# A change to a kernel

A Trainium2 kernel in raw Bass. Each change is traced through the code before it is run; then its result is given, and at the end why.

## The inputs

From the reference program:

~~~python
D_MODEL = 1024
BATCH = 1
SEQ = 256
DEPTH = 2
MLA_HEADS = 8
MLA_NOPE = 64
MLA_ROPE = 32
MLA_V = 64
Q_LORA = 384
KV_LORA = 256
ROPE_BASE = 10000.0
DSA_HEADS = 8
DSA_DIM = 64
IDX_HEADS = 8
IDX_DIM = 32
TOPK_MAX = 256
D_MIX = MLA_HEADS * MLA_V + DSA_HEADS * DSA_DIM
N_EXPERTS = 16
N_GROUPS = 4
EXPERTS_PER_GROUP = N_EXPERTS // N_GROUPS
TOP_K_EXPERTS = 2
GROUP_SCORE_K = 2
D_FF_EXPERT = 512
ALPHA = (2.0 * DEPTH) ** 0.25
BETA = (8.0 * DEPTH) ** -0.25
Q_BLOCK = 128
LN_EPS = 1e-5
RMS_EPS = 1e-6
SPLIT_SIZES = (Q_LORA, KV_LORA, MLA_ROPE, DSA_HEADS * DSA_DIM, DSA_DIM, DSA_DIM,
               IDX_HEADS * IDX_DIM, IDX_DIM, IDX_HEADS)
SPLIT_POINTS = tuple(int(v) for v in np.cumsum(SPLIT_SIZES)[:-1])
IN_COLS = int(sum(SPLIT_SIZES))
DSA_V_START = int(sum(SPLIT_SIZES[:5]))
N_A_LAYERS = DEPTH // 2
N_B_LAYERS = DEPTH - N_A_LAYERS
HG_HEADS = 8
HG_DIM = D_MODEL // HG_HEADS
HG_CHUNK = 32
SW_Q_HEADS = 16
SW_KV_HEADS = 4
SW_WINDOW = 128
REL_BUCKETS = 32
def setup_inputs(seed=0):
    out = dict(first_inputs(seed))
    for name, value in second_inputs(seed + 1).items():
        if name != "x":
            out[name + "_2"] = value
    return out
def setup_inputs(seed=0):
    import zlib
    import numpy as np
    out = dict(_drawn_inputs(seed))
    spreads = {}
    factors = {'q_norm_g': 8.0,
     'kv_norm_g': 8.0,
     'router_bias': 3.987,
     'hgrn_lb_logits_2': 4.801,
     'hgrn_gnorm_w_2': 30.892,
     'swa_sinks_2': 24.175,
     'rel_bias_2': 4.093,
     'ffn_conv_b_2': 8.0}
    for name, (base, spread) in spreads.items():
        noise = np.random.default_rng([zlib.crc32(name.encode()), seed]).standard_normal(out[name].shape)
        drawn = base * np.exp(spread * noise) if base else spread * noise
        out[name] = __import__('jax').numpy.asarray(drawn.astype(out[name].dtype))
    for name, factor in factors.items():
        out[name] = (out[name] * factor).astype(out[name].dtype)
    return out
~~~

## The kernel

This version passes the check below. Parts that the changes do not touch are left out, as marked.

~~~python
from contextlib import ExitStack
import numpy as np
import concourse.bass as bass
from concourse import mybir
from concourse.alu_op_type import AluOpType as ALU
F32 = mybir.dt.float32
F32R = mybir.dt.float32r
I32 = mybir.dt.int32
U32 = mybir.dt.uint32
ACT = mybir.ActivationFunctionType
AX = mybir.AxisListType
P = 128
T = 256
NT = T // P
D = 1024
KD = D // P
DEPTH = 2
ALPHA = (2.0 * DEPTH) ** 0.25
LN_EPS, RMS_EPS = 1e-5, 1e-6
NEG = -1.0e30
PICKED = -3.0e38
Q_LORA, KV_LORA, ROPE, HEADS, HD, IDX_HEADS, IDX_DIM = 384, 256, 32, 8, 64, 8, 32
NOPE = 64
QK = NOPE + ROPE
# ... lines 25 to 37 left out
KEYS = [P * (t + 1) for t in range(NT)]
K0 = [0, P]
NK = sum(KEYS)
SLOPES = [2.0 ** (-8.0 * (h + 1) / HEADS) for h in range(HEADS)]
E, GROUPS, EPG, FF = 16, 4, 4, 512
CAP = 64
# ... lines 44 to 47 left out
SWQ, SWKV, SWD = 16, 4, 64
# ... lines 49 to 52 left out
STEPS = FFN // 256
# ... lines 54 to 60 left out
        self.place, self.before, self.step, self.turns = place, before, 0, 1
class Ring:
    def __init__(self, size):
        self.size, self.count, self.at = size, [0] * size, 0
        self.open = None
    def take(self, place=None):
        if place is None:
            place = self.at % self.size
# ... lines 69 to 83 left out
def const_arrays():
# ... lines 85 to 89 left out
    ident = np.eye(P, dtype=np.float32)
    before = np.triu(np.ones((P, P), np.float32), 1)
    q = np.arange(P)
    causal = np.zeros((P, NK), np.float32)
    for i in range(NT):
        s = np.arange(KEYS[i])
# ... lines 96 to 102 stand in the diff
    rep[HD:, 1] = rep[:HD, 1]
    pos = np.tile(np.arange(CAP, dtype=np.float32), (P, 1))
    eidx = np.tile(np.arange(E, dtype=np.float32), (P, 1))
    gidx = np.tile(np.repeat(np.arange(GROUPS, dtype=np.float32), EPG), (P, 1))
    s, tt = np.arange(P)[:, None], np.arange(P)[None, :]
# ... lines 108 to 126 left out
def plan():
    ring, banks = Ring(NSLOT), Ring(8)
    W, J, freed, order = {}, {}, {}, []
# ... lines 130 to 133 left out
    def job(*name, bank=None):
        J[name] = banks.take(bank)
# ... lines 136 to 138 left out
        for n, by in (("f1", "ikdk"), ("f2", "ikdk"), ("c", "c"), ("iq", "iq"), ("a", "a"), ("b", "b"), ("d", "d"),
                      ("e", "e"), ("qup0", "q10"), ("qup1", "q11"), ("uk", "kn3"), ("uv", "v1")):
# ... lines 141 to 171 left out
    ring.size, ring.at = RAW_SLOTS, 0
# ... lines 173 to 214 left out
def plan_ffn(load, job, ring, banks, order, l):
# ... lines 216 to 230 left out
    for c in range(2):
        job(l, f"U2{c}", bank=c)
    for i in range(GC // 2):
        load((l, f"Fw{i}"), ("down_used", (l - 2) * (GC // 2 - 1) + i + 1, 0) if i < GC // 2 - 1 else (l, "z11"))
    for n, b in (("00", 4), ("01", 5), ("10", 6), ("11", 7)):
        job(l, "z" + n, bank=b)
# ... lines 237 to 249 stand in the diff
            job(l, y + n)
    for n in ("00", "01", "10", "11"):
        job(l, y + "xT" + n)
def build(nc, io, out):
    W, J, freed, order = plan()
    with ExitStack() as ctx:
        def sb(name, shape, dt=F32):
            return ctx.enter_context(nc.sbuf_tensor(name, shape, dt))
        sems = {}
        def sem(name):
            if name not in sems:
                sems[name] = ctx.enter_context(nc.semaphore(name))
            return sems[name]
# ... lines 263 to 265 left out
        bank = [ctx.enter_context(nc.psum_tensor(f"bank{b}", [P, 512], F32)) for b in range(8)]
# ... lines 267 to 277 left out
        ident = sb("ident", [P, P])
# ... lines 279 to 281 left out
        causal, negdist, before = tables[:, 0:NK], tables[:, NK:2 * NK], tables[:, 2 * NK:2 * NK + P]
# ... lines 283 to 288 left out
        ln_mv = sb("ln_mv", [P, NT, 2])
        ln_std = sb("ln_std", [P, NT])
# ... lines 291 to 296 stand in the diff
        eidx = sb("eidx", [P, E])
        gidx = sb("gidx", [P, E])
# ... lines 299 to 315 left out
        sinks = sb("sinks", [P, 2, SWQ])
        sinkexp = sb("sinkexp", [P, SWQ, NT])
        ARENA = 17450
        arena = sb("arena", [P, ARENA])
        def carve(spec):
            got, at = {}, 0
            for name, *shape in spec:
                n = int(np.prod(shape))
                v = arena[:, at:at + n]
                if len(shape) == 2:
                    v = v.rearrange("p (a b) -> p a b", a=shape[0])
                elif len(shape) == 3:
                    v = v.rearrange("p (a b c) -> p a b c", a=shape[0], b=shape[1])
                got[name] = v
                at += n
            assert at <= ARENA, (at, spec)
            return got
# ... lines 333 to 340 stand in the diff
        C = carve([("Qt", HG_HEADS, T), ("Kt", HG_HEADS, T), ("SX", HG_HEADS, P), ("SA", HG_HEADS, NT * P), ("Pd", HG_HEADS, T), ("Sd", HG_HEADS, T),
                   ("Q", HG_HEADS, T), ("K", HG_HEADS, T), ("V", NT, D)])
        C["mixT"] = C["Qt"]
        C["O"] = C["Q"].rearrange("p h t -> p (h t)").rearrange("p (t n) -> p t n", t=NT)
# ... lines 345 to 353 stand in the diff
            v = u.before + more
            return v if i is None or u.step == 0 else v + i * u.step
        def loaded(eng, name, i=None):
            u = W[name]
            v = 16 * (u.before + 1)
            eng.wait_ge(slot_full[u.place], v if i is None else v + i * (16 * u.step))
            return u
        def reuse(pe, name, i=None):
            u = J[name]
            if u.before > 0:
                pe.wait_ge(bank_free[u.place], at(u, i))
            return bank[u.place]
        def done(ins, name):
            ins.then_inc(bank_full[J[name].place], 1)
        def produced(eng, name, i=None):
            eng.wait_ge(bank_full[J[name].place], at(J[name], i, 1))
            return bank[J[name].place]
        def drained(ins, name):
            ins.then_inc(bank_free[J[name].place], 1)
        def evacuated(eng, name, i=None):
            eng.wait_ge(bank_free[J[name].place], at(J[name], i, 1))
        class Chain:
            def __init__(self, eng, name):
                self.eng, self.sem, self.n, self.base = eng, sem(name), 0, None
            def __call__(self, ins):
                self.n += 1
                ins.then_inc(self.sem, 1)
                self.eng.wait_ge(self.sem, self.n if self.base is None else self.base + self.n)
# ... lines 382 to 388 left out
            return w[:, :, :, :].rearrange("p a k n -> p (a k n)")
# ... lines 390 to 396 stand in the diff
            cols = {"f1": (C_DK, C_IQ), "f2": (C_IK, IN_COLS), "iq": (C_IQ, C_IK), "a": (0, 256), "b": (256, 512),
                    "c": (512, C_DQ), "d": (C_DQ, C_DQ + 256), "e": (C_DQ + 256, C_DK)}
            if l >= DEPTH:
# ... lines 400 to 494 left out
        def _(pool):
            pool.memset(ones[:, :], 1.0).then_inc(sem("pool_set"), 1)
# ... lines 497 to 502 stand in the diff
                pool.dma_start(ln_gb[:, 0, :], g.unsqueeze(0).to_broadcast([P, D])).then_inc(sem("ln_rows"), 16)
                pool.dma_start(ln_gb[:, 1, :], b.unsqueeze(0).to_broadcast([P, D])).then_inc(sem("ln_rows"), 16)
            pool.memset(gscore[:, :, :], NEG).then_inc(sem("pool_set2"), 1)
            pool.dma_start(router[:, :, :], io["router_w"].rearrange("(k p) n -> p k n", p=P)).then_inc(sem("router_in"), 16)
            pool.dma_start(rbias[:, :], io["router_bias"].unsqueeze(0).to_broadcast([P, E])).then_inc(sem("router_in"), 16)
# ... lines 508 to 516 stand in the diff
            pool.dma_start(sinks[:, 0, :], io["swa_sinks_2"].to_broadcast([P, SWQ])).then_inc(sem("sinks_in"), 16)
            pool.wait_ge(sem("ln_done"), 8)
# ... lines 519 to 534 left out
            pool.dma_start(F["band"], io["c_band"]).then_inc(sem("band_in"), 16)
            pool.dma_start(F["rel"][0:NBUCKET, :], io["rel_bias_2"]).then_inc(sem("rel_in"), 16)
            pool.dma_start(F["pick"][0:NBUCKET, :], io["c_pick"]).then_inc(sem("rel_in"), 16)
            def conv_rows(l):
                pool.dma_start(F["cw_rows"][0:88, 0, :], io["ffn_conv_w_2"][l].rearrange("k n -> (k n)").rearrange("(r p) -> r p", p=P)[0:88, :]).then_inc(sem("cw_in"), 16)
                pool.dma_start(F["cw_rows"][0:44, 1, :], io["ffn_conv_w_2"][l].rearrange("k n -> (k n)").rearrange("(r p) -> r p", p=P)[88:132, :]).then_inc(sem("cw_in"), 16)
                pool.dma_start(F["cw_rows"][44:88, 1, :], io["ffn_conv_b_2"][l].rearrange("(r p) -> r p", p=P)).then_inc(sem("cw_in"), 16)
# ... lines 542 to 544 left out
            pool.dma_start(skew, F["bias"].rearrange("p h n -> p (h n)")).then_inc(sem("skew_out"), 16)
            pool.wait_ge(sem("skew_out"), 16)
            for t, o in ((0, P), (1, 0)):
                src = bass.AP(skew.tensor, P - 1 + o, [[SWQ * NK - 1, P], [NK, SWQ], [1, KEYS[t]]])
                pool.dma_start(F["bias"][:, :, K0[t]:K0[t] + KEYS[t]], src).then_inc(sem("skew_in"), 16)
            pool.wait_ge(sem("skew_in"), 32)
            pool.wait_ge(sem("band_in"), 16)
# ... lines 552 to 557 stand in the diff
            link = Chain(act, "act_chain")
            act.dma_start(rep[:, :, :], io["c_rep"]).then_inc(sem("rep_in"), 16)
            for l in range(DEPTH):
# ... lines 561 to 563 left out
            act.dma_start(negdist, io["c_negdist"]).then_inc(sem("masks_in"), 16)
            act.dma_start(rope_cs[:, :, :], io["c_rope"].rearrange("t p n -> p t n")).then_inc(sem("masks_in"), 16)
            act.dma_start(before, io["c_before"]).then_inc(sem("masks_in"), 16)
            def copy(dst, src):
                return nc.scalar.activation(dst, src, ACT.Copy)
            def transposed(l, y):
                for t in range(NT):
                    for g in range(2):
                        b = produced(act, (l, f"{y}xT{t}{g}"))
                        drained(copy(xT[:, 4 * g:4 * g + 4, P * t:P * (t + 1)],
                                     b[:, :].rearrange("p (c n) -> p c n", c=4)), (l, f"{y}xT{t}{g}"))
            def split_slot(l, name, n):
                raw = slot(loaded(act, (l, name)), KD, 256)
                for ab in range(2):
                    copy(w_high[n % 2][:, ab, :, :], raw[:, :, P * ab:P * (ab + 1)]).then_inc(sem("high_ready"), 1)
            def transposed_split(l, y, whole=False):
                for t in range(NT):
                    for g in range(2):
                        b = produced(act, (l, f"{y}xT{t}{g}"))
                        if whole:
                            copy(xT[:, 4 * g:4 * g + 4, P * t:P * (t + 1)], b[:, :].rearrange("p (c n) -> p c n", c=4))
                        copy(x_high[:, 4 * g:4 * g + 4, P * t:P * (t + 1)], b[:, :].rearrange("p (c n) -> p c n", c=4)).then_inc(sem("x_high_ready"), 1)
            def norm_std(k):
# ... lines 587 to 617 stand in the diff
                copy(A["ikdk"][64:64 + ROPE, 0, :], b[64:64 + ROPE, 0:T])
                drained(copy(A["ikdk"][:, 1, :], b[:, T:2 * T]), (l, "ikdk"))
                b = produced(act, (l, "iq"))
                drained(copy(A["iqT"], b[:, :].rearrange("p (c n) -> p c n", c=2)), (l, "iq"))
# ... lines 622 to 627 left out
                drained(copy(A["ikdkT"], b[:, :].rearrange("p (c n) -> p c n", c=2)), (l, "rep"))
# ... lines 629 to 639 left out
                for h in range(IDX_HEADS):
# ... lines 641 to 643 left out
                    drained(nc.scalar.activation(A["relu"][:, h % 2, :], b[:, 0:NK], ACT.Relu, scale=IDX_DIM ** -0.5), (l, f"idx{h}"))
# ... lines 645 to 648 left out
                b = produced(act, (l, "ms"))
                nc.scalar.activation(A["rstd"][:, 0, :], b[:, 0:T], ACT.Sqrt, bias=eps[:, 1:2], scale=1.0 / Q_LORA)
# ... lines 651 to 657 stand in the diff
                        drained(copy(A["q_tok"][:, t, 384 * h:384 * (h + 1)], b[:, 0:384]), (l, f"q{t}{h}"))
                for j in range(4):
                    b = produced(act, (l, f"kn{j}"))
                    drained(copy(A["kT"][0:NOPE, 2 * j:2 * j + 2, :], b[0:NOPE, :].rearrange("p (c n) -> p c n", c=2)), (l, f"kn{j}"))
                for t in range(NT):
                    b = produced(act, (l, f"v{t}"))
                    drained(copy(A["v_tok"][:, t, :], b[:, :]), (l, f"v{t}"))
# ... lines 665 to 671 stand in the diff
                def tokens(i):
                    for g in range(2):
                        b = produced(act, (l, f"G{g}"), i)
                        drained(copy(B["xe"][:, 4 * g:4 * g + 4, :], b[:, :].rearrange("p (c n) -> p c n", c=4)), (l, f"G{g}"))
                def pair(i, last=False):
# ... lines 677 to 681 left out
                    drained(copy(B["actT"], b[:, :].rearrange("p (c n) -> p c n", c=MF)), (l, "A"))
                    for g in range(2):
                        b = produced(act, (l, f"Y{g}"), i)
                        drained(copy(B["y"][:, 512 * g:512 * (g + 1)], b[:, :]), (l, f"Y{g}"))
                tokens(0)
                for q in range(4):
                    b = produced(act, (l, f"sgT{q}"))
                    drained(copy(B["sgT"][:, 2 * q:2 * q + 2, :], b[:, :].rearrange("p (c n) -> p c n", c=2)), (l, f"sgT{q}"))
# ... lines 690 to 692 left out
            def overflow(l):
                n_rounds = more_rounds(act, l)
                with act.If(n_rounds > 0):
                    with act.Fori(0, n_rounds) as r:
                        with act.Fori(0, PAIRS) as p:
# ... lines 698 to 701 left out
                            copy(B["sgp"], bank[6][:, 0:T]).then_inc(over(l, "act"), 1)
                            act.wait_ge(over(l, "pe"), 5 * n + 2)
                            nc.scalar.activation(B["silu"], bank[2][:, :], ACT.Silu).then_inc(over(l, "act"), 1)
                            act.wait_ge(over(l, "pe"), 5 * n + 3)
                            copy(B["actT"], bank[4][:, :].rearrange("p (c n) -> p c n", c=MF)).then_inc(over(l, "act"), 1)
                            act.wait_ge(over(l, "pe"), 5 * n + 4)
# ... lines 708 to 714 stand in the diff
                norm_std(2 * l)
                transposed(l, "y")
# ... lines 717 to 723 left out
            def recurrent():
                names = [f"h{n}{i}" for n in "qf" for i in range(4)]
                def split_rows(n):
                    u = loaded(act, (2, rows_name(n)))
                    for ab in range(2):
                        half = slice(SLOT // 2 * ab, SLOT // 2 * (ab + 1))
                        copy(flat(w_high[n % 2])[:, half], slots[u.place][:, half]).then_inc(sem("high_ready"), 1)
# ... lines 731 to 772 left out
            def feed_forward(l):
# ... lines 774 to 779 left out
                def step(j, i, following):
                    base = (l - 2) * STEPS + (STEPS - 1 if i is None else j)
                    more = 0 if i is None else 2 * i
                    for c in range(2):
# ... lines 784 to 788 left out
                        for ab in range(2):
                            w = F["cws"][:, j % 2, :].rearrange("p (k a c) -> p k a c", k=4, a=2)
                            last = nc.scalar.activation(F["conv"][:, 2 * c + ab, :], b[:, T * ab:T * (ab + 1)], ACT.Identity,
                                                        bias=w[:, 3, ab, c:c + 1], scale=w[:, 2, ab, c:c + 1])
                        last.then_inc(sem("conv_begun"), 1)
                    for c in range(2):
                        act.wait_ge(sem("conv_done"), 2 * base + c + 1 + 2 * more)
                        nc.scalar.activation(F["gate"][:, c, :], F["conv"][:, 2 * c, :], ACT.Silu).then_inc(sem("gate_done"), 1)
# ... lines 797 to 805 left out
            recurrent()
            norm_std(4)
# ... lines 808 to 814 stand in the diff
            names = ["kv0"] + [f"sq{i}" for i in range(4)]
            for n in range(2):
# ... lines 817 to 819 left out
            drained(copy(G["kraw"], b[:, :].rearrange("p (c n) -> p c n", c=2)), (3, "kv0"))
            b = produced(act, (3, "vv"))
            drained(copy(G["v"], b[:, :].rearrange("p (c n) -> p c n", c=2)), (3, "vv"))
            for i in range(SWKV):
                b = produced(act, (3, f"kR{i}"))
                drained(copy(G["kR"][:, i, :], b[:, 0:T]), (3, f"kR{i}"))
            for i in range(4):
# ... lines 827 to 829 left out
                drained(copy(G["qT"][:, 2 * i:2 * i + 2, :], b[:, :].rearrange("p (c n) -> p c n", c=2)), (3, f"sq{i}"))
# ... lines 831 to 836 left out
        def _(dve):
# ... lines 838 to 841 left out
            def norm(k, l, y, from_psum):
                for t in range(NT):
                    for h in range(2):
                        cols = slice(512 * h, 512 * (h + 1))
                        if from_psum:
                            b = produced(dve, (l, f"{y}{t}{h}"))
                            ins = V.scalar_tensor_tensor(res[:, t, cols], x_tok[:, t, cols], ALPHA, b[:, :], ALU.mult, ALU.add)
                            drained(ins, (l, f"{y}{t}{h}"))
# ... lines 850 to 855 left out
                    link(V.scalar_tensor_tensor(res[:, t, :], res[:, t, :], ln_mv[:, t, 0:1], ln_gb[:, 0, :], ALU.subtract, ALU.mult))
                    dve.wait_ge(sem("ln_root"), 2 * k + t + 1)
# ... lines 858 to 889 stand in the diff
                    dve.wait_ge(sem("masks_in"), 64)
                evacuated(dve, (l, "dviw"))
# ... lines 892 to 896 left out
                        last = V.scalar_tensor_tensor(work[:, c], A["relu"][:, h % 2, c], iw[:, t, h:h + 1], prev, ALU.mult, ALU.add)
# ... lines 898 to 901 left out
                V.tensor_tensor(A["qaT"], A["qaT"], A["rstd"][:, 0:1, :].to_broadcast([P, 3, T]), ALU.mult).then_inc(sem("latents"), 1)
                V.tensor_tensor(A["kvaT"], A["kvaT"], A["rstd"][:, 1:2, :].to_broadcast([P, 2, T]), ALU.mult).then_inc(sem("latents"), 1)
# ... lines 904 to 932 left out
                        dve.wait_ge(sem("q_roped"), l + 1)
# ... lines 934 to 959 stand in the diff
                    dve.wait_ge(sem("pool_set2"), 1)
                evacuated(dve, (l, "logit"))
                link(V.tensor_tensor(biased[:, :, :], aff[:, :, :], rbias[:, :].unsqueeze(1).to_broadcast([P, NT, E]), ALU.add))
                v = biased[:, :, :].rearrange("p t (g k) -> p (t g) k", g=GROUPS)
                V.tensor_tensor(pairs2[:, :, 0:3], v[:, :, 0:3], v[:, :, 1:4], ALU.add)
# ... lines 965 to 1026 left out
            def overflow(l):
                n_rounds = more_rounds(dve, l)
                with dve.If(n_rounds > 0):
                    V.tensor_copy(most[:, 2:3], most[:, 0:1]).then_inc(over(l, "added"), 1)
                    with dve.Fori(0, n_rounds) as r:
                        V.tensor_scalar(rank[:, :, :], rank[:, :, :], float(CAP), None, ALU.subtract).then_inc(over(l, "ranked"), 1)
                        with dve.Fori(0, PAIRS) as p:
                            n = r * PAIRS + p
                            dve.wait_ge(over(l, "ranked"), r + 1)
                            two = bass.ds(2 * p, 2)
                            for t in range(NT):
                                last = V.tensor_tensor(B["S"][:, t, 0:P].rearrange("p (e s) -> p e s", e=2),
                                                       rank[:, t, two].unsqueeze(2).to_broadcast([P, 2, CAP]),
                                                       pos[:, :].unsqueeze(1).to_broadcast([P, 2, CAP]), ALU.is_equal)
# ... lines 1041 to 1056 left out
                    V.tensor_copy(most[:, 3:4], most[:, 0:1]).then_inc(over(l, "done"), 1)
# ... lines 1058 to 1148 left out
                    V.tensor_tensor(C["O"][:, t, :], C["O"][:, t, :], res[:, t, :], ALU.mult).then_inc(sem("recur_out"), 1)
                dve.wait_ge(sem("recur_out"), 2)
            def feed_forward(l):
# ... lines 1152 to 1161 left out
                def step(j, i, following):
                    base = (l - 2) * STEPS + (STEPS - 1 if i is None else j)
# ... lines 1164 to 1188 left out
                    for c in range(2):
# ... lines 1190 to 1197 left out
                        V.tensor_tensor(g, F["gate"][:, c, :], F["conv"][:, 2 * c + 1, :], ALU.mult).then_inc(sem("gated"), 1)
# ... lines 1199 to 1212 left out
            link(V.tensor_scalar(sinks[:, 1, :], sinks[:, 0, :], -1.0, None, ALU.mult))
            low_tokens(2, "z", 2)
# ... lines 1215 to 1225 stand in the diff
        @block.tensor
        def _(pe):
            mm = nc.tensor.matmul
# ... lines 1229 to 1232 left out
            def tok(t):
                return slice(P * t, P * (t + 1))
            def transpose_x(l, y, ready):
                for t in range(NT):
                    ready(t)
                    for g in range(2):
                        b = reuse(pe, (l, f"{y}xT{t}{g}"))
                        for c in range(4):
# ... lines 1241 to 1275 stand in the diff
                    for h in range(2):
                        b = reuse(pe, (l, f"{y}{t}{h}"))
                        done(product(b[:, :], lambda c: mixT[:, c, tok(t)],
                                     lambda c: slot(us[c // 2], 2, 1024)[:, c % 2, 512 * h:512 * (h + 1)], KD), (l, f"{y}{t}{h}"))
            def mixer(l):
# ... lines 1281 to 1300 left out
                for t in range(NT):
                    o = T + N_IKW * t
                    nc.tensor.transpose(b[:, o:o + N_IKW], A["ikdk"][0:N_IKW, 0, tok(t)], ident[0:N_IKW, 0:N_IKW])
                for t in range(NT):
                    o = O_KR + ROPE * t
                    last = nc.tensor.transpose(b[:, o:o + ROPE], A["ikdk"][64:64 + ROPE, 0, tok(t)], ident[64:64 + ROPE, 64:64 + ROPE])
# ... lines 1307 to 1313 stand in the diff
                pair("a")
                evacuated(pe, (l, "iq"))
                evacuated(pe, (l, "rep"))
                for h in range(IDX_HEADS):
                    b = reuse(pe, (l, f"idx{h}"))
# ... lines 1319 to 1363 left out
                def score(k, t, dst):
                    if k < HEADS:
                        return mm(dst, A["qT"][0:QK, k, tok(t)], A["kT"][0:QK, k, 0:KEYS[t]], start=True, stop=True)
                    h = k - HEADS
                    r = slice(64 * (h % 2), 64 * (h % 2) + 64)
                    return mm(dst, A["dqT"][r, h // 2, tok(t)], A["ikdkT"][r, 1, 0:KEYS[t]], start=True, stop=True)
                def value(k, t):
                    return A["v_tok"][:, t, HD * k:HD * (k + 1)] if k < HEADS else A["dv"][:, t, :]
# ... lines 1372 to 1407 left out
            def gate_up(l, banks_gu):
                for q, (m, half) in enumerate((m, half) for half in range(2) for m in "gu"):
                    ws = [slot(W[(l, f"{m}{e}{half}")], 4, 512) for e in range(2)]
                    for c in range(4):
                        for e in range(2):
                            rows = slice(CAP * e, CAP * (e + 1))
# ... lines 1414 to 1417 left out
            def down(l, out, half):
                for c in range(MF):
                    for e in range(2):
                        rows = slice(CAP * e, CAP * (e + 1))
# ... lines 1422 to 1424 left out
            def experts(l):
# ... lines 1426 to 1432 left out
                def pair(i, last_pair=False):
                    evacuated(pe, (l, "G0"), i)
                    evacuated(pe, (l, "G1"), i)
                    bs = [reuse(pe, (l, "Hg"), i), reuse(pe, (l, "Hu"), i)]
# ... lines 1437 to 1591 left out
                        last = nc.tensor.transpose(b[:, tok(c)], C["O"][:, i // 2, tok(4 * (i % 2) + c)], ident[:, :])
# ... lines 1593 to 1601 left out
            def feed_forward(l):
# ... lines 1603 to 1619 left out
                bs = [[reuse(pe, (l, f"z{t}{h}")) for h in range(2)] for t in range(NT)]
# ... lines 1621 to 1654 left out
            def score(k, t, dst):
                r = slice(64 * (k % 2), 64 * (k % 2) + 64)
                return mm(dst, G["qT"][r, k // 2, tok(t)], G["kR"][r, k // 4, 0:KEYS[t]], start=True, stop=True)
# ... lines 1658 to 1680 left out
~~~

## The check

Each version is built for the chip and then run in the instruction-level simulator with its race detector on. The run must end, and the outputs must be finite and agree with the reference within bounds. A version can fail by a data race, a semaphore race, a deadlock, NaN or inf, wrong values, a read of memory that it has not written, or a refusal by the build. The simulator fills memory that was never written with NaN and refuses most reads of bytes that still belong to an earlier tile. The race detector takes semaphore waits and drains, with what follows from them, as order. Queue order serves between TensorE's matmuls and transposes, except in the row-tile case below; on another engine it does not order a compute instruction's write after an earlier compute instruction's read, whatever the distance. It also counts as data races, when nothing orders them, two engines on one PSUM bank and 32-partition quadrant, reads included; two matmuls from different row tiles of one tiling mode into one bank and quadrant; and two Pool instructions in which different Q7 cores both read or both write the same 16 partitions, the cores being counted from each operand's start partition. A wait on an engine's compute instruction covers its earlier compute instructions. Most reads of SBUF or PSUM bytes last written under another tensor's name are refused, padding included.

## Change 1, to the kernel above

~~~diff
--- before.py
+++ after.py
@@ -96,7 +96,8 @@
         causal[:, K0[i]:K0[i] + KEYS[i]] = np.where(s[None, :] <= (q + i * P)[:, None], 0.0, NEG)
     negdist = np.zeros((P, NK), np.float32)
     for i in range(NT):
-        negdist[:, K0[i]:K0[i] + KEYS[i]] = np.arange(KEYS[i])[None, :] - (q + i * P)[:, None]
+        apart = np.arange(KEYS[i])[None, :] - (q + i * P)[:, None]
+        negdist[:, K0[i]:K0[i] + KEYS[i]] = np.where(apart <= 0, apart, NEG)
     rep = np.zeros((P, 2, P), np.float32)
     rep[:IDX_DIM, 0] = np.tile(np.eye(IDX_DIM), (1, P // IDX_DIM))
     rep[:HD, 1] = np.tile(np.eye(HD), (1, P // HD))
@@ -237,13 +238,15 @@
     if l < 3:
         plan_norm(job, l, "z", False)
 def plan_heads(job, l, heads):
-    for k in range(heads + 3):
-        if k < heads:
-            job(l, f"S{k}")
-        if 0 <= k - 2 < heads:
-            job(l, f"T{k - 2}")
-        if 0 <= k - 3 < heads and (k - 3) % 2 == 0:
-            job(l, f"O{(k - 3) // 2}")
+    for p in range(heads // 2 + 3):
+        if p < heads // 2:
+            job(l, f"S{2 * p}")
+            job(l, f"S{2 * p + 1}")
+        if p >= 3:
+            job(l, f"O{p - 3}")
+        if 0 <= p - 2 < heads // 2:
+            job(l, f"T{2 * p - 4}")
+            job(l, f"T{2 * p - 3}")
 def plan_norm(job, l, y, with_y):
     if with_y:
         for n in ("00", "01", "10", "11"):
@@ -291,6 +294,7 @@
         negmax = sb("negmax", [P, 2 * HEADS, NT])
         rowsum = sb("rowsum", [P, 2 * HEADS, NT])
         rinv = sb("rinv", [P, 2 * HEADS, NT])
+        qscale = sb("qscale", [P, HEADS // 2])
         router = sb("router", [P, KD, E])
         rbias = sb("rbias", [P, E])
         pos = sb("pos", [P, CAP])
@@ -333,8 +337,8 @@
         A = carve([("ikdk", 2, T), ("ikdkT", 2, T), ("iqT", 2, T), ("dqT", 4, T), ("qaT", 3, T), ("kvaT", 2, T),
                    ("sq", 5, T), ("rstd", 2, T), ("q_tok", NT, HEADS * QK), ("rt", NT * HEADS, 2 * 16), ("krt", NT, ROPE), ("kr_tok", NT, QK),
                    ("qT", HEADS, T), ("kT", HEADS, T), ("v_tok", NT, HEADS * HD), ("dv", NT, HD), ("iw", NT, IDX_HEADS),
-                   ("relu", 2, NK), ("work", NK), ("top8", NT, 8), ("msel", NK), ("bias", 2, NK),
-                   ("prob", 3, NK), ("probT", 2, NK)])
+                   ("relu", 2, NK), ("work", NK), ("top8", NT, 8), ("msel", NK), ("probT", 4, NK)])
+        A["prob"] = carve([("used", 20, T), ("prob", 6, NK)])["prob"]
         A["mixT"] = carve([("latents", 10, T), ("mixT", 8, T)])["mixT"]
         B = carve([("S", NT, E * CAP), ("SG", NT, E * CAP), ("sgT", PAIRS, T), ("sgp", T), ("xe", KD, 2 * CAP),
                    ("silu", FF), ("act", FF), ("actT", MF, 2 * CAP), ("y", D)])
@@ -345,9 +349,9 @@
         C["O2"] = C["K"].rearrange("p h t -> p (h t)").rearrange("p (t n) -> p t n", t=NT)
         F = carve([("gT", GC, T), ("conv", 4, T), ("gate", 2, T), ("cw_rows", 2, P), ("cw", 4, CH), ("cws", 2, 16), ("bias", SWQ, NK),
                    ("band", NK), ("rel", SWQ), ("pick", NK)])
-        G = carve([("qT", 8, T), ("kraw", 2, T), ("kR", SWKV, T), ("v", NT, T), ("probT", 2, NK), ("prob", 3, NK)])
+        G = carve([("qT", 8, T), ("kraw", 2, T), ("kR", SWKV, T), ("v", NT, T), ("prob", 6, NK)])
         G["bias"] = F["bias"]
-        G["mixT"] = carve([("used", 54, T), ("mixT", 8, T)])["mixT"]
+        G.update(carve([("used", 54, T), ("mixT", 8, T), ("probT", 4, NK)]))
         def slot(u, k, n):
             return slots[u.place][:, 0:k * n].rearrange("p (k n) -> p k n", k=k)
         def at(u, i, more=0):
@@ -390,7 +394,7 @@
         def rows_name(n):
             return f"h{'iv'[n // 4]}{n % 4 // 2}{n % 2}"
         block = ctx.enter_context(nc.Block())
-        heads_before = {0: 0, 1: 2 * HEADS, 3: 4 * HEADS}
+        pairs_before = {0: 0, 1: HEADS, 3: 2 * HEADS}
         def w_src(name, p=None):
             l, n = name
             win = io["w_in"]
@@ -497,6 +501,10 @@
             pool.memset(eps[:, 0:1], LN_EPS).then_inc(sem("pool_set"), 1)
             pool.memset(eps[:, 1:2], RMS_EPS).then_inc(sem("pool_set"), 1)
             pool.memset(A["kr_tok"], 0.0).then_inc(sem("pool_set"), 1)
+            for h in range(HEADS):
+                pool.wait_ge(sem("pool_set"), 4 + h)
+                pool.memset(qscale[HD * (h % 2):HD * (h % 2) + HD, h // 2:h // 2 + 1], HD ** -0.5 / SLOPES[h]).then_inc(sem("pool_set"), 1)
+            pool.wait_ge(sem("pool_set"), 4 + HEADS)
             def norm_rows(k, g, b):
                 if k:
                     pool.wait_ge(sem("ln_done"), 2 * k)
@@ -508,9 +516,20 @@
             pool.dma_start(pos[:, :], io["c_pos"]).then_inc(sem("router_in"), 16)
             pool.dma_start(eidx[:, :], io["c_eidx"]).then_inc(sem("router_in"), 16)
             pool.dma_start(gidx[:, :], io["c_gidx"]).then_inc(sem("router_in"), 16)
+            def normalise(l, heads, probs):
+                for p in range(heads // 2):
+                    pool.wait_ge(sem("rinv_ready"), pairs_before[l] + p + 1)
+                    k = 2 * p % 6
+                    for t in range(NT):
+                        w = probs[:, k:k + 2, K0[t]:K0[t] + KEYS[t]]
+                        by = rinv[:, 2 * p:2 * p + 2, t:t + 1].to_broadcast([P, 2, KEYS[t]])
+                        ins = nc.gpsimd.tensor_tensor(w, w, by, ALU.mult)
+                    ins.then_inc(sem("probs_ready"), 1)
             norm_rows(0, io["ln1_g"][0], io["ln1_b"][0])
+            normalise(0, 2 * HEADS, A["prob"])
             norm_rows(1, io["ln2_g"][0], io["ln2_b"][0])
             norm_rows(2, io["ln1_g"][1], io["ln1_b"][1])
+            normalise(1, 2 * HEADS, A["prob"])
             norm_rows(3, io["ln2_g"][1], io["ln2_b"][1])
             pool.dma_start(lb_rows[:, :], io["hgrn_lb_logits_2"].rearrange("a (c p) -> (a c) p", p=P)).then_inc(sem("lb_in"), 16)
             pool.dma_start(gnorm[:, :], io["hgrn_gnorm_w_2"].to_broadcast([P, P])).then_inc(sem("gnorm_in"), 16)
@@ -552,6 +571,7 @@
             nc.gpsimd.tensor_tensor(F["bias"], F["bias"], F["band"].unsqueeze(1).to_broadcast([P, SWQ, NK]), ALU.add).then_inc(sem("bias_ready"), 1)
             norm_rows(6, io["ln_mix_g_2"][1], io["ln_mix_b_2"][1])
             conv_rows(1)
+            normalise(3, SWQ, G["prob"])
             norm_rows(7, io["ln_ffn_g_2"][1], io["ln_ffn_b_2"][1])
         @block.scalar
         def _(act):
@@ -587,31 +607,26 @@
                 for t in range(NT):
                     act.wait_ge(sem("ln_moments"), 2 * k + t + 1)
                     nc.scalar.activation(ln_std[:, t:t + 1], ln_mv[:, t, 1:2], ACT.Sqrt, bias=eps[:, 0:1]).then_inc(sem("ln_root"), 1)
-            def softmax_heads(l, heads, probs, probsT, outT, sink=False, scaled_here=0):
-                base = heads_before[l]
-                for k in range(heads + 4):
-                    if k < heads:
-                        act.wait_ge(sem("max_ready"), base + k + 1)
+            def softmax_heads(l, heads, probs, probsT, outT, sink=False, copied_here=0):
+                for p in range(heads // 2 + 4):
+                    for k in (2 * p, 2 * p + 1) if p < heads // 2 else ():
+                        evacuated(act, (l, f"S{k}"))
                         if sink:
                             nc.scalar.activation(sinkexp[:, k, :], negmax[:, k, :], ACT.Exp, bias=sinks[:, 0, k:k + 1])
                         for t in range(NT):
-                            w = probs[:, k % 3, K0[t]:K0[t] + KEYS[t]]
-                            last = nc.scalar.activation(w, w, ACT.Exp, bias=negmax[:, k, t:t + 1], accum_out=rowsum[:, k, t:t + 1])
-                        last.then_inc(sem("exp_done"), 1)
-                    if 1 <= k <= scaled_here:
-                        j = k - 1
-                        act.wait_ge(sem("rinv_ready"), l * scaled_here + j + 1)
-                        for t in range(NT):
-                            w = probs[:, j % 3, K0[t]:K0[t] + KEYS[t]]
-                            last = nc.scalar.activation(w, w, ACT.Copy, scale=rinv[:, j, t:t + 1])
-                        last.then_inc(sem("probs_scaled"), 1)
-                    if 0 <= k - 2 < heads:
-                        b = produced(act, (l, f"T{k - 2}"))
-                        drained(copy(probsT[:, k % 2, :], b[:, 0:NK]), (l, f"T{k - 2}"))
-                    if k >= 4 and k % 2 == 0:
-                        j = (k - 4) // 2
-                        b = produced(act, (l, f"O{j}"))
-                        drained(copy(outT[:, j, :], b[:, 0:T]), (l, f"O{j}"))
+                            w = probs[:, k % 6, K0[t]:K0[t] + KEYS[t]]
+                            last = nc.scalar.activation(w, w, ACT.Exp, bias=negmax[:, k, t:t + 1], scale=-1.0, accum_out=rowsum[:, k, t:t + 1])
+                        if k % 2:
+                            last.then_inc(sem("exp_done"), 1)
+                    if 0 <= p - 4:
+                        b = produced(act, (l, f"O{p - 4}"))
+                        drained(copy(outT[:, p - 4, :], b[:, 0:T]), (l, f"O{p - 4}"))
+                    for k in (2 * p - 4, 2 * p - 3):
+                        if 0 <= k < copied_here:
+                            b = produced(act, (l, f"T{k}"))
+                            if k >= 4:
+                                produced(act, (l, f"O{k // 2 - 2}"))
+                            drained(copy(probsT[:, k % 4, :], b[:, 0:NK]), (l, f"T{k}"))
             def mixer(l):
                 b = produced(act, (l, "ikdk"))
                 copy(A["ikdk"][0:N_IKW, 0, :], b[0:N_IKW, 0:T])
@@ -651,7 +666,9 @@
                 drained(nc.scalar.activation(A["rstd"][:, 1, :], b[:, T:2 * T], ACT.Sqrt, bias=eps[:, 1:2], scale=1.0 / KV_LORA), (l, "ms"))
                 for i, n in enumerate("de"):
                     b = produced(act, (l, n))
-                    drained(copy(A["dqT"][:, 2 * i:2 * i + 2, :], b[:, :].rearrange("p (c n) -> p c n", c=2)), (l, n))
+                    for c in range(2):
+                        last = nc.scalar.activation(A["dqT"][:, 2 * i + c, :], b[:, T * c:T * (c + 1)], ACT.Copy, scale=qscale[:, 2 * i + c:2 * i + c + 1])
+                    drained(last, (l, n))
                 for t in range(NT):
                     for h in range(2):
                         b = produced(act, (l, f"q{t}{h}"))
@@ -665,7 +682,7 @@
                 for j in range(4):
                     b = produced(act, (l, f"qT{j}"))
                     drained(copy(A["qT"][0:QK, 2 * j:2 * j + 2, :], b[0:QK, :].rearrange("p (c n) -> p c n", c=2)), (l, f"qT{j}"))
-                softmax_heads(l, 2 * HEADS, A["prob"], A["probT"], A["mixT"], scaled_here=HEADS)
+                softmax_heads(l, 2 * HEADS, A["prob"], A["probT"], A["mixT"], copied_here=HEADS)
             def experts(l):
                 b = produced(act, (l, "logit"))
                 drained(nc.scalar.activation(aff[:, :, :], b[:, 0:NT * E].rearrange("p (t e) -> p t e", t=NT), ACT.Sigmoid), (l, "logit"))
@@ -708,7 +725,7 @@
                             for g in range(2):
                                 last = copy(B["y"][:, 512 * g:512 * (g + 1)], bank[5 + g][:, :])
                             last.then_inc(over(l, "act"), 1)
-            act.wait_ge(sem("pool_set"), 4)
+            act.wait_ge(sem("pool_set"), 4 + HEADS)
             transposed(0, "in")
             for l in range(DEPTH):
                 mixer(l)
@@ -808,7 +825,7 @@
             transposed_split(2, "y")
             for i in range(SWQ):
                 b = produced(act, (2, f"rb{i}"))
-                drained(copy(F["bias"][:, i, :], b[:, 0:NK]), (2, f"rb{i}"))
+                drained(nc.scalar.activation(F["bias"][:, i, :], b[:, 0:NK], ACT.Copy, scale=SWD ** 0.5), (2, f"rb{i}"))
             feed_forward(2)
             norm_std(5)
             transposed_split(2, "z", whole=True)
@@ -858,32 +875,28 @@
                     link(V.reciprocal(ln_std[:, t:t + 1], ln_std[:, t:t + 1]))
                     V.scalar_tensor_tensor(x_tok[:, t, :], res[:, t, :], ln_std[:, t:t + 1], ln_gb[:, 1, :], ALU.mult, ALU.add)\
                         .then_inc(sem("ln_done"), 1)
-            def softmax_head(l, k, probs, scale, bias, sink=False):
-                base = heads_before[l]
+            def softmax_scores(l, k, probs, scale, bias, sink=False):
                 b = produced(dve, (l, f"S{k}"))
-                if k >= 3:
-                    produced(dve, (l, f"T{k - 3}"))
-                ins = V.scalar_tensor_tensor(probs[:, k % 3, :], b[:, 0:NK], scale, bias, ALU.mult, ALU.add)
-                drained(ins, (l, f"S{k}"))
-                evacuated(dve, (l, f"S{k}"))
-                for t in range(NT):
-                    last = V.tensor_reduce(negmax[:, k, t:t + 1], probs[:, k % 3, K0[t]:K0[t] + KEYS[t]], AX.X, ALU.max, negate=True)
+                if k >= 6:
+                    produced(dve, (l, f"T{k - 6}"))
+                for t in range(NT):
+                    c = slice(K0[t], K0[t] + KEYS[t])
+                    start = sinks[:, 1, k:k + 1] if sink else -PICKED
+                    last = V.tensor_tensor_reduce(out=probs[:, k % 6, c], in0=b[:, c], in1=bias[:, c], scale=-scale, scalar=start,
+                                                  op0=ALU.add, op1=ALU.min, accum_out=negmax[:, k, t:t + 1])
+                drained(last, (l, f"S{k}"))
+            def reciprocals(l, p, sink=False):
+                dve.wait_ge(sem("exp_done"), pairs_before[l] + p + 1)
+                two = slice(2 * p, 2 * p + 2)
                 if sink:
-                    link(last)
-                    last = V.tensor_scalar(negmax[:, k, :], negmax[:, k, :], sinks[:, 1, k:k + 1], None, ALU.min)
-                last.then_inc(sem("max_ready"), 1)
-            def normalise(l, k, probs, sink=False):
-                dve.wait_ge(sem("exp_done"), heads_before[l] + k + 1)
-                if sink:
-                    link(V.tensor_tensor(rowsum[:, k, :], rowsum[:, k, :], sinkexp[:, k, :], ALU.add))
-                if l < DEPTH and k < HEADS:
-                    V.reciprocal(rinv[:, k, :], rowsum[:, k, :]).then_inc(sem("rinv_ready"), 1)
-                    return
-                link(V.reciprocal(rinv[:, k, :], rowsum[:, k, :]))
-                for t in range(NT):
-                    w = probs[:, k % 3, K0[t]:K0[t] + KEYS[t]]
-                    last = V.tensor_scalar(w, w, rinv[:, k, t:t + 1], None, ALU.mult)
-                last.then_inc(sem("probs_ready"), 1)
+                    link(V.tensor_tensor(rowsum[:, two, :], rowsum[:, two, :], sinkexp[:, two, :], ALU.add))
+                V.reciprocal(rinv[:, two, :], rowsum[:, two, :]).then_inc(sem("rinv_ready"), 1)
+            def copy_probs(l, p, probsT):
+                for k in (2 * p, 2 * p + 1):
+                    b = produced(dve, (l, f"T{k}"))
+                    if k >= 4:
+                        produced(dve, (l, f"O{k // 2 - 2}"))
+                    drained(V.tensor_copy(probsT[:, k % 4, :], b[:, 0:NK]), (l, f"T{k}"))
             def mixer(l):
                 work, causal_, iw = A["work"], causal, A["iw"]
                 if l == 0:
@@ -934,26 +947,30 @@
                 b = produced(dve, (l, "krT"))
                 drained(V.tensor_copy(A["kT"][NOPE:QK, :, :], b[NOPE:QK, 0:T].unsqueeze(1).to_broadcast([ROPE, HEADS, T])), (l, "krT"))
                 pr = A["prob"]
-                for k in range(2 * HEADS + 1):
-                    if k < HEADS:
-                        softmax_head(l, k, pr, QK ** -0.5, causal_)
-                    elif k < 2 * HEADS:
-                        j = k - HEADS
-                        link(V.scalar_tensor_tensor(A["bias"][:, k % 2, :], negdist, SLOPES[j], A["msel"], ALU.mult, ALU.add))
-                        softmax_head(l, k, pr, HD ** -0.5, A["bias"][:, k % 2, :])
-                    if k >= 1:
-                        normalise(l, k - 1, pr)
-                    if k < HEADS:
-                        for t in range(NT):
-                            last = V.max(A["top8"][:, t, :], work[:, K0[t]:K0[t] + KEYS[t]])
-                        link(last)
-                        for t in range(NT):
-                            c = slice(K0[t], K0[t] + KEYS[t])
-                            last = V.match_replace(work[:, c], A["top8"][:, t, :], work[:, c], PICKED)
-                        link(last)
-                    if k == HEADS - 1:
+                def pick_eight():
+                    for t in range(NT):
+                        last = V.max(A["top8"][:, t, :], work[:, K0[t]:K0[t] + KEYS[t]])
+                    link(last)
+                    for t in range(NT):
+                        c = slice(K0[t], K0[t] + KEYS[t])
+                        last = V.match_replace(work[:, c], A["top8"][:, t, :], work[:, c], PICKED)
+                    link(last)
+                for p in range(HEADS + 2):
+                    for k in (2 * p, 2 * p + 1) if p < HEADS else ():
+                        if k < HEADS:
+                            softmax_scores(l, k, pr, QK ** -0.5, causal_)
+                        else:
+                            softmax_scores(l, k, pr, SLOPES[k - HEADS], A["msel"])
+                    if 1 <= p <= HEADS:
+                        reciprocals(l, p - 1)
+                    if HEADS // 2 <= p - 2:
+                        copy_probs(l, p - 2, A["probT"])
+                    if p < HEADS // 2:
+                        pick_eight()
+                        pick_eight()
+                    if p == HEADS // 2 - 1:
                         link(V.tensor_scalar(work, work, PICKED / 2, 1.0, ALU.is_lt, ALU.subtract))
-                        link(V.scalar_tensor_tensor(A["msel"], work, -NEG, causal_, ALU.mult, ALU.add))
+                        link(V.scalar_tensor_tensor(A["msel"], work, -NEG, negdist, ALU.mult, ALU.add))
             def route(l):
                 if l == 0:
                     dve.wait_ge(sem("router_in"), 80)
@@ -1215,11 +1232,13 @@
             for n, name in enumerate(["kv0"] + [f"sq{i}" for i in range(4)]):
                 low_slot(3, name, KV_UNIT + n)
             dve.wait_ge(sem("bias_ready"), 1)
-            for k in range(SWQ + 1):
-                if k < SWQ:
-                    softmax_head(3, k, G["prob"], SWD ** -0.5, G["bias"][:, k, :], sink=True)
-                if k >= 1:
-                    normalise(3, k - 1, G["prob"], sink=True)
+            for p in range(SWQ // 2 + 2):
+                for k in (2 * p, 2 * p + 1) if p < SWQ // 2 else ():
+                    softmax_scores(3, k, G["prob"], SWD ** -0.5, G["bias"][:, k, :], sink=True)
+                if 1 <= p <= SWQ // 2:
+                    reciprocals(3, p - 1, sink=True)
+                if p >= 2:
+                    copy_probs(3, p - 2, G["probT"])
             norm(6, 3, "y", True)
             feed_forward(3)
             norm(7, 3, "z", True)
@@ -1241,35 +1260,33 @@
                             last = nc.tensor.transpose(b[:, P * c:P * (c + 1)], x_tok[:, t, P * (4 * g + c):P * (4 * g + c + 1)], ident[:, :])
                         done(last, (l, f"{y}xT{t}{g}"))
             def heads(l, n, score, value, probs, probsT):
-                for k in range(n + 3):
-                    if k < n:
-                        b = reuse(pe, (l, f"S{k}"))
+                for p in range(n // 2 + 3):
+                    if p < n // 2:
+                        bs = [reuse(pe, (l, f"S{2 * p + i}")) for i in range(2)]
                         for t in range(NT):
-                            last = score(k, t, b[:, K0[t]:K0[t] + KEYS[t]])
-                        done(last, (l, f"S{k}"))
-                    if 0 <= k - 2 < n:
-                        j = k - 2
-                        b = reuse(pe, (l, f"T{j}"))
-                        if l < DEPTH and j < HEADS:
-                            pe.wait_ge(sem("probs_scaled"), HEADS * l + j + 1)
-                        else:
-                            pe.wait_ge(sem("probs_ready"), HEADS * l + j - HEADS + 1 if l < DEPTH else HEADS * DEPTH + j + 1)
-                        for c in range(3):
-                            last = nc.tensor.transpose(b[:, tok(c)], probs[:, j % 3, tok(c)], ident[:, :])
-                        done(last, (l, f"T{j}"))
-                    if 0 <= k - 3 < n:
-                        j = k - 3
-                        o = f"O{j // 2}"
-                        if j % 2 == 0:
-                            reuse(pe, (l, o))
-                        b = bank[J[(l, o)].place]
-                        rows = slice(64 * (j % 2), 64 * (j % 2) + 64)
-                        evacuated(pe, (l, f"T{j}"))
-                        mm(b[rows, 0:P], value(j, 0), probsT[:, j % 2, 0:P], start=True, stop=True)
-                        mm(b[rows, P:T], value(j, 0), probsT[:, j % 2, P:2 * P], start=True, stop=False)
-                        last = mm(b[rows, P:T], value(j, 1), probsT[:, j % 2, 2 * P:3 * P], start=False, stop=True)
-                        if j % 2:
-                            done(last, (l, o))
+                            for i in range(2):
+                                last = score(2 * p + i, t, bs[i][:, K0[t]:K0[t] + KEYS[t]])
+                                if t == NT - 1:
+                                    done(last, (l, f"S{2 * p + i}"))
+                    if p >= 3:
+                        j = p - 3
+                        b = reuse(pe, (l, f"O{j}"))
+                        for i in range(2):
+                            evacuated(pe, (l, f"T{2 * j + i}"))
+                        for c, t in enumerate((0, 0, 1)):
+                            for i in range(2):
+                                k = 2 * j + i
+                                q = slice(0, P) if c == 0 else slice(P, T)
+                                last = mm(b[64 * i:64 * i + 64, q], value(k, t), probsT[:, k % 4, tok(c)], start=(c < 2), stop=(c != 1))
+                        done(last, (l, f"O{j}"))
+                    if 0 <= p - 2 < n // 2:
+                        j = p - 2
+                        pe.wait_ge(sem("probs_ready"), pairs_before[l] + j + 1)
+                        for k in (2 * j, 2 * j + 1):
+                            b = reuse(pe, (l, f"T{k}"))
+                            for c in range(3):
+                                last = nc.tensor.transpose(b[:, tok(c)], probs[:, k % 6, tok(c)], ident[:, :])
+                            done(last, (l, f"T{k}"))
             def project_out(l, y, mixT, names):
                 us = [loaded(pe, (l, n)) for n in names]
                 for t in range(NT):
@@ -1307,7 +1324,7 @@
                 done(last, (l, "dviw"))
                 if l == 0:
                     pe.wait_ge(sem("rep_in"), 16)
-                    pe.wait_ge(sem("pool_set"), 4)
+                    pe.wait_ge(sem("pool_set"), 4 + HEADS)
                 b = reuse(pe, (l, "rep"))
                 mm(b[:, 0:T], rep[0:IDX_DIM, 0, :], A["ikdk"][0:IDX_DIM, 0, :], start=True, stop=True)
                 done(mm(b[:, T:2 * T], rep[0:HD, 1, :], A["ikdk"][0:HD, 1, :], start=True, stop=True), (l, "rep"))
~~~

### Trace

1. The hunks, in order.
- `negdist` takes NEG above the diagonal.
- `plan_heads` orders jobs per pair: S, S, O, T, T.
- New `qscale` [128, 4].
- `A`: `bias` is gone, `probT` has 4 slots, and `prob` has 6 slots at offset 20·T.
- `G`: `prob` has 6 slots, and `probT` (4 slots) follows `mixT`.
- `pairs_before` = {0:0, 1:8, 3:16}.
- Pool: 8 `qscale` memsets on `pool_set`; `normalise` waits `rinv_ready` and increments `probs_ready`; three calls.
- ACT `softmax_heads`: waits S evacuated, Exp with `scale=-1.0`, one `exp_done` per pair, T copies for k < `copied_here`.
- `dqT` copies scaled by `qscale`; the `pool_set` waits rise to 12; `rb` copies scaled by 8.
- DVE: `tensor_tensor_reduce`, `reciprocals`, `copy_probs`, pair loops, `msel` built from `negdist`.
- PE `heads`: pairs interleaved.

2. Arena, in words per partition, NK = 384.
- A: ikdk 0–512, ikdkT 512–1024, iqT –1536, dqT –2560, qaT –3328, kvaT –3840, sq –5120, rstd –5632, q_tok –7168, rt –7680, krt –7744, kr_tok 7744–7936.
- The tail is qT 2048, kT 2048, v_tok 1024, dv 128, iw 16, relu 768, work 384, top8 16, msel 384, probT 1536, which ends at 16288 ≤ 17450.
- `A["prob"]` is 5120–7424, covering rstd, q_tok and half of rt. It stays clear of kr_tok and of mixT (2560–4608).
- Are rstd, q_tok and rt dead before the first score write? The `S0` matmul reads qT, which comes from q_tok through the rope and the transposes. DVE waits `produced(S0)`. The rope lines and the wait on qT are left out.
- G: qT 2048, kraw 512, kR 1024, v 512, prob 4096–6400.
- F: bias starts at GC·256 + 1024 + 512 + 256 + 4·CH + 32. The 88+44 rows give FFN = 2816, so GC = 22 and CH = 44 by inference, placing bias at 7632–13776. G prob ends below it.
- G mixT is 13824–15872 and probT is 15872–17408 ≤ 17450. All views lie in the one tensor `arena`.

3. `pool_set` and `qscale`. Four increments come first. At h = 0 Pool waits ≥4, memsets and reaches 5; at h = 7 it waits ≥11 and reaches 12. Each memset waits on the one before, which orders the Q7 cores. ACT and PE wait 12. Head h goes to rows 64·(h%2), column h//2, matching `dqT[r, h // 2]`, and all four columns are written on all 128 partitions. A pointer scale on Copy appeared before as `scale=rinv[...]`. `drained(last)` covers the first copy.

4. Values.
- The reduce writes −scale·(s + bias), and its min is −max of the logit. Exp computes −w + negmax = logit − max.
- DSA: slope·(qk·0.125/slope + msel) matches the old sum. The largest factor is 32. Masked entries are −1e30 or −2e30 times a slope of at least 1/256, finite and exponentiating to 0.
- Layer 3: 0.125·(s + 8·bias + band), and the band still masks. The seed −sink gives min(negmax, −sink), as the removed `tensor_scalar` did. The seed 3e38 is finite.
- The semantics of `tensor_tensor_reduce` are not printed; the Trainium skill does not say whether the seed is scaled.
- `msel` is linked at p = 3, before its first use at p = 4. Four pairs times two picks gives 8 rounds.

5. Counts. `exp_done`, `rinv_ready` and `probs_ready` each rise 8 per layer, so the bases 0, 8 and 16 agree. `norm_rows(1)` waits `ln_done` ≥2, which follows the layer 0 attention, so `normalise(0)` before it blocks nothing. The same holds for calls 1 and 3.

6. Prob slots.
- The DVE write of slot k%6 waits `produced(T{k-6})`, which follows the Pool multiply and Exp through `probs_ready`, `rinv_ready` and `exp_done`.
- In `normalise`, t = 0 touches columns 0–128 and t = 1 touches 128–384. Every operand starts at partition 0, so each core keeps its own 16 partitions.
- probT slot k%4 waits `produced(O{k//2-2})`, the matmuls that read head k−4.

7. Banks, assuming round-robin from the current position and numbering the jobs.
- S0 0, S1 1, S2 2, S3 3, S4 4, S5 5, T0 6, T1 7, S6 8, S7 9, O0 10, T2 11, T3 12, S8 13, S9 14, O1 15, T4 16, T5 17, S10 18, S11 19, O2 20, T6 21, T7 22.
- Job n waits for job n−8 to drain. S9 needs T0, drained by ACT at p = 2. S11 needs T2. S10 needs O0, drained by ACT at p = 4 after S8 and S9 are evacuated, and PE issues both before S10.
- T7 needs S9. S12 (23) needs O1, drained by ACT at p = 5 after S10 and S11.
- DVE at p = 6 issues S12, S13, recip 5, then copies T8 and T9, which PE issues at p = 6 after O3. That needs T6 and T7, copied by ACT at p = 5 once PE p = 5 has issued them. The chain advances with no cycle.
- At the tail, ACT drains O7 at p = 11 and DVE copies T14 and T15 at p = 9.

8. The interleaved scores. For k < 8 both heads use rows 0:96. For k ≥ 8, head 2p uses rows 0:64 and head 2p+1 uses rows 64:128, two row tiles, but `bs[0]` and `bs[1]` are different banks. A later job on the same bank waits `bank_free`. Each bank is read by DVE alone after `done`, and ACT reads only SBUF there.

9. The O matmuls. Both heads use K = 128, so there is one row tile, with outputs in quadrants 0–1 and 2–3. The flags are c = 0 start and stop, c = 1 start, c = 2 accumulate and stop. The Trainium skill (PSUM — Partial Sum Buffer) states that the start flag clears bits only on the written quadrants, so head 1's start leaves head 0's group intact. Values use t = 0, 0, 1 as before.

10. Neighbours on ACT and DVE.
- Exp reads `negmax` and `probs` after `evacuated(S k)`, whose increment sits on the last reduce and covers t = 0.
- `sinkexp` precedes the Exp that carries `exp_done`.
- The DVE add to `rowsum` is linked before `reciprocal`.
- The reuse of `rinv`, `rowsum` and `negmax` by the next layer follows the `ln_done` chain.
- The rewrite of `msel` and `work` in layer 1 follows linked DVE instructions.
- The layer 3 ACT call is left out; the default `copied_here=0` leaves T copies to DVE, which copies all 16.

11. Weighing. No printed line gives a fault that is certain. The open points are builder acceptance of `tensor_tensor_reduce` and the unprinted ordering of q_tok readers. The riskiest new access is the DVE write into prob over rstd, q_tok and rt, closed by `produced(dve, (l, f"S{k}"))`, with slot reuse closed by `produced(dve, (l, f"T{k - 6}"))`. The forecast is a pass.

Verdict before the run: it passes the check (chance of passing: 66 in 100).

### Result

The version passed the check. It also gave the right result on a Trainium2 chip.

## Why change 1 passed

A near version failed with a data race:

~~~text
RaceCondition: Serialization hazard (Pool instruction with Q7 core 4 writing SBUF partitions 64-79 then Pool instruction with Q7 core 0 writing SBUF partitions 64-79): the earlier instruction is Pool instruction #8 and engine Pool is only synchronized with Pool instructions through #4 when the current instruction issues; two Q7 cores both reading, or both writing, the same 16 SBUF partitions at the same time can corrupt data and hang the Pool engine (seen on trn2 hardware). Make the Pool engine wait for the earlier instruction's completion before it issues the current one.
Earlier instruction:
[cut]
~~~

From that version to this one:

~~~diff
--- before.py
+++ after.py
@@ -395,5 +395,4 @@
             return f"h{'iv'[n // 4]}{n % 4 // 2}{n % 2}"
         block = ctx.enter_context(nc.Block())
-        heads_before = {0: 0, 1: 2 * HEADS, 3: 4 * HEADS}
         pairs_before = {0: 0, 1: HEADS, 3: 2 * HEADS}
         def w_src(name, p=None):
@@ -504,5 +503,7 @@
             pool.memset(A["kr_tok"], 0.0).then_inc(sem("pool_set"), 1)
             for h in range(HEADS):
+                pool.wait_ge(sem("pool_set"), 4 + h)
                 pool.memset(qscale[HD * (h % 2):HD * (h % 2) + HD, h // 2:h // 2 + 1], HD ** -0.5 / SLOPES[h]).then_inc(sem("pool_set"), 1)
+            pool.wait_ge(sem("pool_set"), 4 + HEADS)
             def norm_rows(k, g, b):
                 if k:
@@ -608,8 +609,7 @@
                     nc.scalar.activation(ln_std[:, t:t + 1], ln_mv[:, t, 1:2], ACT.Sqrt, bias=eps[:, 0:1]).then_inc(sem("ln_root"), 1)
             def softmax_heads(l, heads, probs, probsT, outT, sink=False, copied_here=0):
-                base = heads_before[l]
                 for p in range(heads // 2 + 4):
                     for k in (2 * p, 2 * p + 1) if p < heads // 2 else ():
-                        act.wait_ge(sem("max_ready"), base + k + 1)
+                        evacuated(act, (l, f"S{k}"))
                         if sink:
                             nc.scalar.activation(sinkexp[:, k, :], negmax[:, k, :], ACT.Exp, bias=sinks[:, 0, k:k + 1])
@@ -885,7 +885,5 @@
                     last = V.tensor_tensor_reduce(out=probs[:, k % 6, c], in0=b[:, c], in1=bias[:, c], scale=-scale, scalar=start,
                                                   op0=ALU.add, op1=ALU.min, accum_out=negmax[:, k, t:t + 1])
-                last.then_inc(sem("max_ready"), 1)
-                dve.wait_ge(sem("max_ready"), heads_before[l] + k + 1)
-                drained(V.engine_nop(), (l, f"S{k}"))
+                drained(last, (l, f"S{k}"))
             def reciprocals(l, p, sink=False):
                 dve.wait_ge(sem("exp_done"), pairs_before[l] + p + 1)
~~~

The most fragile new place is the Pool loop that fills `qscale`. For odd h the memset covers partitions 64 to 127 but starts at partition 64. The check counts Q7 cores from each operand's start partition, so core 0 writes partitions 64-79 there. A memset that starts at partition 0 and spans all 128 gives those partitions to core 4.

The near version had no wait in the loop. Its message names core 4 and then core 0 writing partitions 64-79. The pair is likely one of the earlier full-height memsets, such as `pool.memset(A["kr_tok"], 0.0)`, and the `qscale` memset for h = 1; the message prints no operand names.

The deciding rule comes from the message: two Q7 cores may not both write the same 16 partitions unless Pool waits for the earlier instruction, even on different bytes. On trn2 this has been seen to corrupt data and hang the engine, as the message says; the near version was not run on a chip.

`pool.wait_ge(sem("pool_set"), 4 + h)` makes each memset wait for all earlier ones, at values 4 to 11. `pool.wait_ge(sem("pool_set"), 4 + HEADS)`, value 12, orders the last one before later full-height Pool work such as the `gscore` memset. The earlier memsets needed no wait, since all start at partition 0 and their bytes differ. Removing only the final wait was not run.

The trace in hindsight. Step 3 decided it: it counted `pool_set` from 4 to 12 and noted that each memset waits on the one before, which orders the Q7 cores. It gave the rows as 64·(h%2) but did not tie the odd-h start at partition 64 to the count of Q7 cores, and it did not name the Pool's own final wait at 12; step 11 ranked the prob overlay as riskiest instead. Step 2 rested on left-out lines for the q_tok readers and inferred GC = 22 and CH = 44; step 7 assumed round-robin banks; step 10 rested on left-out layer 3 lines. The result settles that the build accepts `tensor_tensor_reduce`, that its seed gives values within bounds, and that the detector finds no race on the overlay.

To carry over. When a change adds Pool compute instructions whose operand starts at a partition other than 0, check whether different Q7 cores then both read or both write the same 16 partitions as an earlier Pool instruction; if so, make Pool wait for the earlier instruction's completion before it issues the later one, and likewise before the next full-height Pool instruction, even where the bytes differ.
